# A change to a kernel

A Trainium2 kernel in raw Bass. Each change is traced through the code before it is run; then its result is given, and at the end why.

## The inputs

From the reference program:

~~~python
D_MODEL = 1024
BATCH = 1
SEQ = 512
DEPTH = 1
N_Q_HEADS = 16
N_KV_HEADS = 2
HEAD_DIM = 64
Q_PER_KV = N_Q_HEADS // N_KV_HEADS
WINDOW = 128
BLOCK = 128
ROPE_THETA = 500000.0
ROPE_DIM = HEAD_DIM // 4
ATTN_W = N_Q_HEADS * HEAD_DIM
KV_W = N_KV_HEADS * HEAD_DIM
CONV_CH = D_MODEL
CONV_WIDTH = 31
D_FF = 2816
PLE_DIM = 256
EPS = 1e-6
NEG_INF = -1e30
SPLIT_SIZES = (ATTN_W, KV_W, KV_W, 2 * CONV_CH, 2 * D_MODEL)
D_IN = sum(SPLIT_SIZES)
CHUNK = 64
MIX_WIDTH = D_MODEL
POOL_WIDTH = MIX_WIDTH // 2
POOL_WINDOWS = (2, 4, 8, 16)
POOL_GROUPS = len(POOL_WINDOWS)
POOL_GROUP_DIM = POOL_WIDTH // POOL_GROUPS
DN_WIDTH = MIX_WIDTH - POOL_WIDTH
DN_HEADS = 4
DN_HEAD_DIM = DN_WIDTH // DN_HEADS
CONV_K = 4
IN_COLS = POOL_WIDTH + 4 * DN_WIDTH + 2 * DN_HEADS
MEM_LEN = 256
XA_HEADS = 4
XA_HEAD_DIM = D_MODEL // XA_HEADS
D_FF_2 = 4 * D_MODEL
_drawn_inputs = setup_inputs
def setup_inputs(seed=0):
    out = dict(first_inputs(seed))
    for name, value in second_inputs(seed + 1).items():
        if name != "x":
            out[name + "_2"] = value
    return out
def setup_inputs(seed=0):
    import zlib
    import numpy as np
    out = dict(_drawn_inputs(seed))
    spreads = {}
    factors = {'q_norm': 8.0,
     'k_norm': 8.0,
     'sinks': 8.0,
     'dw_b': 4.417,
     'conv_ln_g': 2.899,
     'conv_ln_b': 8.0,
     'ffn2_norm': 2.922,
     'ple_gate_norm': 5.893,
     'a_log_2': 3.201,
     'dt_bias_2': 8.0,
     'dn_out_norm_g_2': 4.824,
     'norm_xattn_g_2': 8.0,
     'mem_norm_g_2': 8.0,
     'norm_mlp_g_2': 7.014}
    for name, (base, spread) in spreads.items():
        noise = np.random.default_rng([zlib.crc32(name.encode()), seed]).standard_normal(out[name].shape)
        drawn = base * np.exp(spread * noise) if base else spread * noise
        out[name] = __import__('jax').numpy.asarray(drawn.astype(out[name].dtype))
    for name, factor in factors.items():
        out[name] = (out[name] * factor).astype(out[name].dtype)
    return out
~~~

## The kernel

This version passes the check below. Parts that the changes do not touch are left out, as marked.

~~~python
import numpy as np
T, D = 512, 1024
EPS = 1e-6
NHEAD, NKV = 16, 2
DFF, DFF2, MEM = 2816, 4096, 256
DNH = 4
NEG = -1e30
def gain_layout():
    out, at = {}, 0
    for name, n in (("ffn1_norm", 8), ("mix_norm", 8), ("q_norm", 1), ("k_norm", 1), ("sinks", 16),
                    ("dw_w", 248), ("dw_b", 8), ("conv_ln_g", 8), ("conv_ln_b", 8), ("ffn2_norm", 8),
                    ("ple_norm", 8), ("ple_gate_norm", 8), ("norm_mix_g_2", 8), ("pool_scale_2", 4),
# ... lines 13 to 68 left out
    def tick(self, kind, *names, by=1):
        kind = f"{self.tag}_{kind}"
        self.count[kind] = self.count.get(kind, 0) + by
        for name in names:
            assert name not in self.book.new, name
            self.book.new[name] = kind, self.count[kind]
        return self.sem(kind), by
    def wait_ge(self, *name):
        if self.book.known is None:
            return
        kind, value = self.book.known[name]
        if self.met.get(kind, 0) < value:
            self.met[kind] = value
            self.e.wait_ge(self.sem(kind), value)
def build(nc, io, book, plan):
# ... lines 84 to 88 left out
    MUL, ADD, SUB = ALU.mult, ALU.add, ALU.subtract
    GL, GN = gain_layout()
    ctx = ExitStack()
    with ctx:
# ... lines 93 to 95 left out
        def at(name, off, shape, dt=F32):
            n = 2 if dt == BF16 else 4
            for s in shape[1:]:
                n *= s
            assert base + off + n <= limit, (name, base + off + n - limit)
            return nc.alloc_sbuf_tensor_at(name, shape, dt, offset=base + off)
# ... lines 102 to 109 left out
        RAWS, WS = 3, 3
        x = glob("x", [128, 8, T])
        Hh, Hl = glob("Hh", [128, 8, T], F32R), glob("Hl", [128, 8, T], F32R)
# ... lines 113 to 118 left out
        cg = glob("cg", [128, 260])
        gains = glob("gains", [128, GN])
        small = glob("small", [128, 512])
        CB = cursor[0]
        c1 = at("c1", CB, [128, 1152])
        maskB = at("maskB", CB + 4608, [128, 256], BF16)
        identB = at("identB", CB + 5120, [128, 128], BF16)
        c2 = at("c2", CB, [128, 1088])
        PB = CB + 5376
        ident, ones, epsc = cg[:, 0:128], cg[:, 128:256], cg[:, 256:257]
        perm, ropeC, ropeS = c1[:, 0:128], c1[:, 128:640], c1[:, 640:1152]
        inclT = c2[:, 0:128]
        banks = [ctx.enter_context(nc.psum_tensor(f"ps{i}", [128, T], F32)) for i in range(8)]
        A_hi = {t: [at(f"{t}Ah{i}", PB + 32768 * i, [128, 8, T], F32R) for i in range(2)] for t in ("f1", "f2", "f3")}
        A_lo = {t: [at(f"{t}Al{i}", PB + 32768 * i + 16384, [128, 8, T], F32R) for i in range(2)] for t in ("f1", "f2", "f3")}
        aol, mg = at("aol", PB, [128, 8, T], F32R), at("mg", PB + 16384, [128, 8, T])
        upad = at("upad", PB + 32768, [128, 8, 544])
# ... lines 136 to 143 stand in the diff
        rq = at("rq", QB + 45056, [128, 160])
        sgb = at("sgb", PB + 70656, [128, 8, T])
        moh, mol = at("moh", PB + 32768, [128, 8, T], F32R), at("mol", PB + 16384, [128, 8, T], F32R)
        raw2 = [at(f"raw2{i}", PB + 65536 + 4096 * i, [128, 1024]) for i in range(2)]
        hi2 = at("hi2", PB + 73728, [128, 1024], F32R)
        lo2 = [at(f"lo2{i}", PB + 77824 + 4096 * i, [128, 1024], F32R) for i in range(2)]
        early = ("w_in", "attn_proj", "conv_proj")
# ... lines 151 to 185 left out
        vm = ph2("vm", [128, 2, D])
# ... lines 187 to 192 left out
        def cols(name, n):
            if name not in small_at:
                small_at[name] = small_next[0]
                small_next[0] += n
                assert small_next[0] <= 512
            return small[:, small_at[name]:small_at[name] + n]
        def gcol(name, j=0, n=1):
            a = GL[name][0] + j
            return gains[:, a:a + n]
        out_r = io["out"].rearrange("(j p) t -> p j t", p=128)
        x_r = io["x"].rearrange("(j p) t -> p j t", p=128)
        make = lambda kind: ctx.enter_context(nc.semaphore(f"s_{kind}"))
        pieces, ends, held_by, bank_of, starts_at = [], {}, {}, {}, [0]
        ring = list(range(8))
# ... lines 207 to 213 stand in the diff
            return [i for i in range(len(plan)) if is_early(i)]
        def early_at(i):
            a = 131072 * (i - early_pieces()[0])
            return lo_d[a:a + 131072].rearrange("(p f) -> p f", p=128)
        def ps(key):
            return banks[bank_of[key]]
# ... lines 220 to 232 left out
        def tensor_program(pe):
            e = pe.e
            def take(key, pin=False):
                b = ring.pop(0)
                if not pin:
                    ring.append(b)
                bank_of[key] = b
                if b in held_by:
                    pe.wait_ge("free", held_by[b])
                held_by[b] = key
                return banks[b]
            def piece(name, row, nk, cols, width=128):
# ... lines 245 to 248 left out
                lo = wlo[i % WS][:, :].rearrange("p (k c) -> p k c", c=width)
                return i, h, lo
            def gemm(key, name, row, nk, cols, xh, xl, xn, k0=0, n=T, part=None, pin=False):
                if part != "last":
                    take(key, pin or part == "first")
                out = ps(key)[:, 0:n]
                k = 0
                while k < nk:
                    m = min(8, nk - k)
                    i, h, lo = piece(name, row + k, m, cols)
                    pe.wait_ge("whi", i)
                    for kk in range(m):
                        at_ = k0 + k + kk
                        pe.wait_ge("hi", xn, at_)
                        pe.wait_ge("lo", xn, at_)
                        a, c = xh[:, at_, 0:n], xl[:, at_, 0:n]
                        e.matmul(out, h[:, kk, :], a, start=part != "last" and k + kk == 0, stop=False)
                        e.matmul(out, h[:, kk, :], c, start=False, stop=False)
                        pe.wait_ge("wlo", i)
                        done = part != "first" and k + kk == nk - 1
                        ins = e.matmul(out, lo[:, kk, :], a, start=False, stop=done)
                    ins.then_inc(*pe.tick("gemm", ("piece", i), *([("gemm", key)] if k + m == nk and part != "first" else [])))
                    k += m
                if part == "last":
                    ring.append(bank_of[key])
                ends[(*key, "first") if part == "first" else key] = len(pieces)
# ... lines 275 to 278 left out
            def spread(key, c, up, pin=False):
                b = take(("R", key), pin)
                pe.wait_ge(*up)
                for k in range(c.shape[1]):
                    ins = e.matmul(b[:, 128 * k:128 * k + 128], c[:, k:k + 1].to_broadcast([128, 128]), ident, start=True, stop=True)
                ins.then_inc(*pe.tick("spread", ("spread", key)))
            def norm_columns(name, nb=4):
                b = take(("cols", name))
                pe.wait_ge("ld", "cg")
# ... lines 288 to 305 left out
            ffn("f1", "f1", Hh, Hl, "ffn1_wgu", "ffn1_wdown", True, [nothing, lambda: norm_columns("f1"), lambda: norm_R("f1")])
            def gated(j, part):
                gemm(("ca" if part == 0 else "cb", j), "w_in", 0, 8, [(1280 + 1024 * part + 128 * j, 128)], Hh, Hl, "mix", pin=part == 0)
# ... lines 309 to 311 left out
            norm_columns("mix")
            gated(0, 1)
            norm_R("mix")
# ... lines 315 to 317 left out
            gemm("v", "w_in", 0, 8, [(1152, 128)], Hh, Hl, "mix")
            ssq, ssk = take("ssq", pin=True), take("ssk", pin=True)
            pe.wait_ge("ld", "c1")
            def rope_stats(tile):
                s, g = scr[3 + tile % 2], scr[tile % 2]
                pe.wait_ge("rope_sq", tile)
                for b in range(4):
                    into = ssk[:, 2 * b:2 * b + 2] if tile == 0 else ssq[:, 16 * b + 2 * tile - 2:16 * b + 2 * tile]
                    ins = e.matmul(into, s[:, 128 * b:128 * b + 128], cg[:, 257:259], start=True, stop=True)
                ins.then_inc(*pe.tick("sums", ("rope_ss", tile)))
                b2 = take(("perm", tile))
# ... lines 329 to 335 stand in the diff
                    for b in range(4):
                        ins = e.transpose(bv[:, 128 * b:128 * b + 128], scr[2][:, 128 * b:128 * b + 128], ident)
# ... lines 338 to 351 stand in the diff
                if what == "ga":
                    gemm(("ga", j), "w_in", 0, 8, [(3328 + 128 * j, 128)], Hh, Hl, "mix")
                elif what == "gb":
                    gate_b(j)
                else:
                    gated(j, what == "cb")
            filler(*fill[0])
# ... lines 359 to 397 stand in the diff
            scores(1)
            pe.wait_ge("vp")
            for i in range(len(groups)):
# ... lines 401 to 404 left out
                if i + 2 < len(groups):
                    scores(i + 2)
            pv(len(groups) - 1)
            gate_b(2)
            for j in range(8):
                gemm(("ap", j), "attn_proj", 0, 8, [(128 * j, 128)], aoh, aol, "ao")
                if j == 2:
                    take(("cols", "ln"))
                    pe.wait_ge("conv_sum")
                    columns("ln", acc, ps(("cols", "ln")))
                if j == 3:
                    spread("ln_mu", cols("mu", 4), ("mu",))
                if j == 6:
                    b = take(("cols", "lnv"))
                    pe.wait_ge("sum", "lnv", 7)
                    columns("lnv", acc, b)
                if j == 7:
                    spread("ln_r", cols(("r", "lnv"), 4), ("r", "lnv"))
# ... lines 423 to 475 left out
            for b in range(4):
                sl = slice(128 * b, 128 * b + 128)
# ... lines 478 to 487 left out
            def chunk(h):
                bg = take(("bg", h))
                e.matmul(bg[:, :], cg[32:36, 32 + h:33 + h].to_broadcast([4, 128]), grow, start=True, stop=True).then_inc(*pe.tick("rows", ("bg", h)))
                bb = take(("bb", h))
                e.matmul(bb[:, :], cg[0:4, h:h + 1].to_broadcast([4, 128]), brow, start=True, stop=True).then_inc(*pe.tick("rows", ("bb", h)))
                kk, kq = take(("kk", h)), take(("kq", h))
                pe.wait_ge("qk", 4 + h)
                for blk in range(4):
                    sl, sq = slice(128 * blk, 128 * blk + 128), slice(4 + 128 * blk, 132 + 128 * blk)
# ... lines 497 to 499 left out
                for blk in range(4):
                    sl, sq = slice(128 * blk, 128 * blk + 128), slice(4 + 128 * blk, 132 + 128 * blk)
# ... lines 502 to 519 left out
            def level(lv, between=lambda: None):
                for h in range(4):
# ... lines 522 to 524 left out
                    for blk in range(4):
                        sl = slice(128 * blk, 128 * blk + 128)
# ... lines 527 to 561 left out
            def pool_out(g):
# ... lines 563 to 565 left out
                pe.wait_ge("lo", "pool", g)
# ... lines 567 to 569 left out
                e.matmul(b[:, :], wp_l[:, g, :], Hh[:, g, :], start=False, stop=True).then_inc(
# ... lines 571 to 593 left out
            for c in range(4):
# ... lines 595 to 609 left out
                if c < 3:
# ... lines 611 to 614 left out
                    ins.then_inc(*pe.tick("rule", ("kv", c)))
# ... lines 616 to 642 left out
            def v_x(half, between):
                two = [take(("xv", half, 0)), take(("xv", half, 1))]
                for m in range(4):
                    if m in between:
                        between[m]()
                    i, h, lo = piece("w_xv_2", 2 * m, 2, [(512 * half, 512)], 512)
# ... lines 649 to 657 left out
                    ins.then_inc(*pe.tick("gemm", ("piece", i), *([("gemm", ("xv", half))] if m == 3 else [])))
                ends["xv", half] = len(pieces)
            def scores_x(h):
                two = [take(("xs", h, 0)), take(("xs", h, 1))]
# ... lines 662 to 718 left out
        def sync_program(sp):
# ... lines 720 to 723 left out
            def weights(upto):
                for i in range(before.get("at", 0), min(upto, len(plan))):
# ... lines 726 to 733 left out
                    if is_early(i):
                        sp.wait_ge("kept", i)
                        sp.wait_ge("piece", i - WS)
                        e.dma_start(wlo[i % WS][:, 0:n].bitcast(F32), early_at(i)).then_inc(*sp.tick(f"lo{i % WS}", ("wlo", i), by=16))
                    before["at"] = i + 1
            def keep(m):
                i = early_pieces()[m]
                sp.wait_ge("lo2", m)
                e.dma_start(early_at(i), lo2[m % 2][:, :].bitcast(F32)).then_inc(*sp.tick(f"kept{m % 2}", ("kept", i), by=16))
# ... lines 743 to 766 left out
            sp.wait_ge("lo", "mo", 7)
# ... lines 768 to 778 left out
        def scalar_program(act):
            e = act.e
            before = {}
            def weights(upto):
                for i in range(before.get("at", 0), min(upto, len(plan))):
# ... lines 784 to 787 left out
                    e.copy(whi[i % WS][:, 0:n], raw[i % RAWS][:, 0:n]).then_inc(*act.tick("whi", ("whi", i)))
# ... lines 789 to 791 left out
            def make_early(n):
                for m in range(before.get("early", 0), min(before.get("early", 0) + n, len(early_pieces()))):
# ... lines 794 to 796 left out
                    e.copy(hi2[:, :], raw2[m % 2][:, :]).then_inc(*act.tick("hi2", ("hi2", m)))
                    before["early"] = m + 1
            def high(dst, src, xn, k, *more):
                e.copy(dst, src).then_inc(*act.tick("hi", ("hi", xn, k), *more))
# ... lines 801 to 805 left out
            def norm_tile(name, gname, j, src, hi, n=T):
                e.activation(hi[:, j, 0:n], src, AF.Copy, scale=gcol(gname, j)).then_inc(*act.tick("hi", ("hi", name, j)))
                squares(name, j, src, n)
            def deviation(key, n, scale, *frees):
                act.wait_ge("cols", key)
                e.activation(cols(("sd", key), n), ps(("cols", frees[0] if frees else key))[:, 0:n], AF.Sqrt, bias=epsc, scale=scale).then_inc(
                    *act.tick("sd", ("sd", key), ("free", ("cols", frees[0] if frees else key))))
            def norm_R(name, prev, n=T):
                act.wait_ge("spread", name)
                if prev:
                    act.wait_ge("R_done", prev)
                e.copy(Rt[:, 0:n], ps(("R", name))[:, 0:n]).then_inc(*act.tick("R", ("R", name), ("free", ("R", name))))
# ... lines 818 to 843 left out
            e.dma_start(gains[:, 0:8], io["gains"][:, 0:8]).then_inc(*act.tick("ld_gains", ("ld", "first"), by=16))
# ... lines 845 to 847 left out
            act.wait_ge("ld", "first")
            for j in range(8):
                act.wait_ge("ld", f"x{j}")
                e.activation(Hh[:, j, :], x[:, j, :], AF.Copy, scale=gcol("ffn1_norm", j)).then_inc(*act.tick("hi", ("hi", "f1", j)))
# ... lines 852 to 856 left out
            act.wait_ge("ld", "gains")
            act.wait_ge("ld", "cg")
# ... lines 859 to 862 left out
                norm_tile("mix", "mix_norm", j, x[:, j, :], Hh)
# ... lines 864 to 878 left out
            e.copy(scr[2][:, :], ps("v")[:, :]).then_inc(*act.tick("v", ("v",), ("free", "v")))
            def rope(tile):
                s, g = scr[3 + tile % 2], scr[tile % 2]
                act.wait_ge("gemm", ("rope", tile))
                if tile >= 2:
                    act.wait_ge("rope_ss", tile - 2)
                e.activation(s[:, :], ps(("rope", tile))[:, :], AF.Square).then_inc(*act.tick("rope_sq", ("rope_sq", tile)))
                if tile >= 2:
                    act.wait_ge("rope", tile - 2)
                e.activation(g[:, :], ps(("rope", tile))[:, :], AF.Copy, scale=gcol("q_norm" if tile else "k_norm")).then_inc(
                    *act.tick("rope_g", ("rope_g", tile), ("free", ("rope", tile))))
            def head_deviation(key, n, at_):
                c = rq[:, at_:at_ + 4 * n]
                act.wait_ge("hd_ss", key)
                e.activation(c, c, AF.Sqrt, bias=epsc, scale=1.0 / 64).then_inc(*act.tick("sd", ("hd_sd", key)))
            for tile in range(9):
                after(("rope", tile))
# ... lines 896 to 917 stand in the diff
                for u in range(2):
                    for par in range(2):
                        h = 2 * u + par
                        b = ps(("sc", i, par))
                        ins = e.activation(P4[:, h, lo:256], b[:, 256 * u + lo:256 * u + 256], AF.Exp, bias=nm[:, h:h + 1],
                                           scale=fac[:, h:h + 1], accum_out=sm[:, h:h + 1])
                        if u == 1:
                            ins.then_inc(*act.tick("soft", ("free", ("sc", i, par)), *([("exp", i)] if par else [])))
                act.wait_ge("es", i)
                e.activation(es, es, AF.Exp).then_inc(*act.tick("soft", ("sink", i)))
                act.wait_ge("rd", i)
                act.wait_ge("exp", i)
                for h in range(4):
# ... lines 931 to 946 stand in the diff
            def filler(what, j):
                after((what, j))
                if what == "cb":
# ... lines 950 to 955 left out
            for i in range(len(groups)):
# ... lines 957 to 960 left out
                if i + 2 < len(groups):
                    soft(i + 2)
            pv(len(groups) - 1)
# ... lines 964 to 969 left out
            def ln_silu(j):
                act.wait_ge("ln", j)
                e.activation(upad[:, j, 32:544], upad[:, j, 32:544], AF.Silu, bias=gcol("conv_ln_b", j), scale=gcol("conv_ln_g", j)).then_inc(*act.tick("silu", ("c", j)))
# ... lines 973 to 980 left out
            for j in range(8):
                after(("ap", j))
                if j == 2:
                    act.wait_ge("cols", "ln")
                    e.activation(cols("mu", 4), ps(("cols", "ln"))[:, 0:4], AF.Copy, scale=1.0 / D).then_inc(*act.tick("sd", ("mu",), ("free", ("cols", "ln"))))
# ... lines 986 to 1000 left out
            for j in range(8):
                after(("cp", j))
                act.wait_ge("m", j)
                act.wait_ge("lo", "c", 7)
# ... lines 1005 to 1074 left out
            def qk_deviation(key, last):
                act.wait_ge("cols", ("qk", last))
                e.activation(cols(("sd", key), 16), ps(("cols", key))[:, 0:16], AF.Sqrt, bias=epsc, scale=1.0).then_inc(
# ... lines 1078 to 1099 left out
            e.activation(a2, a2, AF.Exp, scale=-1.0).then_inc(*act.tick("ab", ("ab2",)))
# ... lines 1101 to 1118 left out
            e.copy(tc[:, 0:16], ps("bt2")[:, 0:16]).then_inc(*act.tick("tc", ("tc0",), ("free", "bt2")))
            e.copy(tc[:, 16:48], ps("bt")[:, 0:32]).then_inc(*act.tick("tc", ("tc1",)))
# ... lines 1121 to 1127 left out
            def chunk(h):
# ... lines 1129 to 1135 left out
                e.activation(flat(Xm, h), flat(Xm, h), AF.Exp, scale=-1.0).then_inc(*act.tick("decay", ("decay", h)))
# ... lines 1137 to 1148 left out
            def turn_T(lv):
                for h in range(4):
# ... lines 1151 to 1153 left out
                    e.copy(flat(Tm, h), ps(("tt", lv, h))[:, :]).then_inc(*act.tick("Tm", ("Tm", lv, h), ("free", ("tt", lv, h))))
            def level(lv):
                for h in range(4):
# ... lines 1157 to 1159 left out
                    e.copy(flat(Xm, h), ps(("ix", lv, h))[:, :]).then_inc(*act.tick("Xm", ("Xm", lv, h), ("free", ("ix", lv, h))))
# ... lines 1161 to 1188 left out
            def pool_out(g):
                act.wait_ge("gemm", ("po", g))
                act.wait_ge("pl", 3)
                e.activation(scr[po[g]][:, :], ps(("po", g))[:, :], AF.Copy, scale=gcol("pool_scale_2", g)).then_inc(
# ... lines 1193 to 1263 left out
            def v_x(half):
                act.wait_ge("gemm", ("xv", half))
                act.wait_ge("r", "mem")
                for a in range(2):
                    e.activation(vm[:, a, 512 * half:512 * half + 512], ps(("xv", half, a))[:, :], AF.Copy,
                                 scale=cols(("r", "mem"), 2)[:, a:a + 1]).then_inc(
# ... lines 1270 to 1334 left out
        def vector_program(dve):
            e = dve.e
            before = {}
            def weights(upto):
# ... lines 1339 to 1348 left out
            def make_early(n):
                for m in range(before.get("early", 0), min(before.get("early", 0) + n, len(early_pieces()))):
                    dve.wait_ge("raw2", m)
                    dve.wait_ge("hi2", m)
                    if m >= 2:
                        dve.wait_ge("kept", early_pieces()[m - 2])
# ... lines 1355 to 1358 left out
            def low(dst, src, hi, xn, k, *more):
                dve.wait_ge("hi", xn, k)
                e.tensor_tensor(dst, src, hi.bitcast(F32), SUB).then_inc(*dve.tick("lo", ("lo", xn, k), *more))
# ... lines 1362 to 1366 left out
            def low_scaled(name, gname, j, src, hi, lo, n=T):
                dve.wait_ge("hi", name, j)
                e.scalar_tensor_tensor(out=lo[:, j, 0:n], in0=src, scalar=gcol(gname, j), in1=hi[:, j, 0:n].bitcast(F32), op0=MUL, op1=SUB).then_inc(
# ... lines 1370 to 1380 left out
            def glu(tag, f, rest=lambda: None, final=False):
                b = next(i for i in range(len(f0[tag])) if f < f0[tag][i] + blocks[tag][i])
                s, k = scr[f % 3], f - f0[tag][b]
                dve.wait_ge("R", tag)
# ... lines 1385 to 1396 left out
            def add_down(tag, b, j, scale):
# ... lines 1398 to 1401 left out
                e.scalar_tensor_tensor(out=xj, in0=ps((tag, "d", b, j))[:, :], scalar=scale, in1=xj, op0=MUL, op1=ADD).then_inc(
                    *dve.tick("x", ("x", tag, b, j), ("free", (tag, "d", b, j))))
            dve.wait_ge("ld", "first")
# ... lines 1405 to 1410 left out
            dve.wait_ge("ld", "cg")
            dve.wait_ge("ld", "gains")
# ... lines 1413 to 1425 left out
                        norm_tile("mix", "mix_norm", j, x[:, j, :], Hh, Hl)
            conv_at = [0]
            def conv(n):
                for at_ in range(conv_at[0], min(conv_at[0] + n, 248)):
# ... lines 1430 to 1439 left out
                    if k == 30 and j % 2:
                        dve.wait_ge("conv", j, 30)
                        if j == 1:
                            dve.wait_ge("cols", "mix")
# ... lines 1444 to 1450 left out
            def gate(j):
                s = scr[j % 3] if j < 4 else scr[3 + j % 2]
                dve.wait_ge("R", "mix")
# ... lines 1454 to 1465 left out
            e.tensor_copy(identB[:, :], ident).then_inc(*dve.tick("mask", ("identB",)))
# ... lines 1467 to 1469 left out
            e.tensor_copy(maskB[:, :], P8[:, 0, :]).then_inc(*dve.tick("mask", ("maskB",)))
# ... lines 1471 to 1480 left out
            dve.wait_ge("kept", early_pieces()[-1])
            c4 = {"k": (rq[:, 0:8].rearrange("p (b h) -> p b h", b=4), 2), "q": (rq[:, 16:80].rearrange("p (b h) -> p b h", b=4), 16)}
            nsinks = rq[:, 80:96]
            def rope(tile):
                g, r = scr[tile % 2], scr[2]
                dst = q[:, tile - 1, :] if tile else kr[:, :]
                dve.wait_ge("perm", tile)
                if tile == 0:
                    dve.wait_ge("vt")
                else:
                    dve.wait_ge("rope", tile - 1)
                e.tensor_tensor(r[:, :], ropeS, ps(("perm", tile))[:, :], MUL).then_inc(*dve.tick("rope", ("rope_r", tile), ("free", ("perm", tile))))
                e.tensor_tensor(g[:, :], g[:, :], ropeC, MUL).then_inc(*dve.tick("rope", ("rope_c", tile)))
                dve.wait_ge("rope_c", tile)
                e.tensor_tensor(dst, g[:, :], r[:, :], ADD).then_inc(*dve.tick("rope", ("rope", tile)))
            def head_norm(key, ss):
                c, n = c4[key]
                rb = cols(("r", "mix"), 4).unsqueeze(2).to_broadcast([128, 4, n])
                e.tensor_tensor(c, rb, ps(ss)[:, 0:4 * n].rearrange("p (b h) -> p b h", b=4), MUL).then_inc(*dve.tick("head", ("hd0", key), ("free", ss)))
                dve.wait_ge("hd0", key)
                e.tensor_tensor(c, c, rb, MUL).then_inc(*dve.tick("head", ("hd_ss", key)))
                dve.wait_ge("hd_sd", key)
                at_ = {"k": 0, "q": 16}[key]
                e.reciprocal(rq[:, at_:at_ + 4 * n], rq[:, at_:at_ + 4 * n]).then_inc(*dve.tick("head", ("hd1", key)))
                dve.wait_ge("hd1", key)
                e.tensor_tensor(c, c, rb, MUL).then_inc(*dve.tick("head", ("hd", key)))
            for tile in range(9):
                after(("rope", tile))
                conv(5)
                if tile:
                    rope(tile - 1)
# ... lines 1512 to 1525 stand in the diff
                times_R(sgb[:, j, :], ps(("gb", j))[:, :], "gate", *names)
            def filler(what, j):
                after((what, j))
# ... lines 1529 to 1537 left out
            rope(8)
            dve.wait_ge("rope_ss", 8)
            head_norm("q", "ssq")
            q4 = c4["q"][0]
            dve.wait_ge("hd", "q")
# ... lines 1543 to 1552 stand in the diff
                    dve.wait_ge("q8")
                    dve.wait_ge("nsinks")
                for par in range(2):
                    ins = e.tensor_reduce(m2[:, :, par], ps(("sc", i, par))[:, :].rearrange("p (u k) -> p u k", u=2)[:, :, lo:256], AX.X, ALU.max)
                ins.then_inc(*dve.tick("soft", ("mx", i)))
                dve.wait_ge("mx", i)
                e.tensor_tensor(mx, mx, q4[:, n, h0:h0 + 4], MUL).then_inc(*dve.tick("soft", ("mx2", i)))
                dve.wait_ge("mx2", i)
                e.scalar_tensor_tensor(out=nm, in0=mx, scalar=-1.0, in1=nsinks[:, h0:h0 + 4], op0=MUL, op1=ALU.min).then_inc(*dve.tick("soft", ("nm", i)))
                dve.wait_ge("nm", i)
                e.tensor_tensor(es, nm, gcol("sinks", h0, 4), ADD).then_inc(*dve.tick("soft", ("es", i)))
                conv(5)
                dve.wait_ge("exp", i)
                dve.wait_ge("sink", i)
                e.tensor_tensor(sm, sm, es, ADD).then_inc(*dve.tick("soft", ("den", i)))
# ... lines 1568 to 1575 stand in the diff
                    *dve.tick("lo", *names))
            soft(0)
            filler(*fill[1])
            soft(1)
            for i in range(len(groups)):
# ... lines 1581 to 1583 left out
                if i + 2 < len(groups):
                    soft(i + 2)
            pv(len(groups) - 1)
# ... lines 1587 to 1590 left out
            mu_bank = lambda: ps(("R", "ln_mu"))[:, :]
            def center(j):
                dve.wait_ge("spread", "ln_mu")
# ... lines 1594 to 1596 left out
                names = [("xc", j)] + ([("free", ("R", "ln_mu"))] if j == 7 else [])
                e.tensor_tensor(upad[:, j, 32:544], upad[:, j, 32:544], mu_bank(), SUB).then_inc(*dve.tick("ln", *names))
            def ln_r(j):
                u = upad[:, j, 32:544]
                dve.wait_ge("spread", "ln_r")
                names = [("ln", j)] + ([("free", ("R", "ln_r"))] if j == 7 else [])
                e.tensor_tensor(u, u, ps(("R", "ln_r"))[:, :], MUL).then_inc(*dve.tick("ln", *names))
# ... lines 1604 to 1652 left out
            for j in range(8):
# ... lines 1654 to 1656 left out
                dve.wait_ge("sq", "mix", j)
# ... lines 1658 to 1667 left out
            def unit(j):
                names = [("e", j)] + ([("free", ("R", "e"))] if j == 7 else [])
                dve.wait_ge("spread", "e")
                dve.wait_ge("sq", "e", 7)
                e.scalar_tensor_tensor(out=eb[:, j, :], in0=eb[:, j, :], scalar=gcol("ple_norm", j), in1=ps(("R", "e"))[:, :], op0=MUL, op1=MUL).then_inc(
# ... lines 1673 to 1690 left out
            def gate_sig(j):
                names = [("pg_r", j), ("free", ("pg", j))] + ([("R_done", "gate")] if j == 7 else [])
                dve.wait_ge("R", "gate")
# ... lines 1694 to 1716 left out
            def conv4_in(i):
                dve.wait_ge("R", "mix2")
# ... lines 1719 to 1735 left out
            def unit_qk(i):
                sc = 128.0 ** -0.5 if i < 4 else 1.0
                dve.wait_ge("spread", ("qk", i))
                e.scalar_tensor_tensor(out=qkv[:, i, 4:516], in0=qkv[:, i, 4:516], scalar=sc, in1=ps(("R", ("qk", i)))[:, :], op0=MUL, op1=MUL).then_inc(
# ... lines 1740 to 1772 left out
            for c in range(4):
                sl = slice(128 * c, 128 * c + 128)
# ... lines 1775 to 1778 left out
            e.tensor_tensor(dv, gv[:, :, 127:128].to_broadcast([4, 4, 128]), gv, SUB).then_inc(*dve.tick("ab", ("drow",)))
# ... lines 1780 to 1851 left out
            def pool(g):
                w = 2 << g
                two, sh = (scr[4], scr[5]), 1
# ... lines 1855 to 1939 left out
            def on_unit(c):
                s3 = scr[4 + c % 2][:, :].rearrange("p (h c) -> p h c", h=4)
                sl = slice(128 * c, 128 * c + 128)
# ... lines 1943 to 1949 left out
                dve.wait_ge("spread", ("on", c))
                dve.wait_ge("on_z", c)
                e.tensor_tensor(scr[4 + c % 2][:, :], scr[4 + c % 2][:, :], ps(("R", ("on", c)))[:, :], MUL).then_inc(
# ... lines 1953 to 1956 left out
                e.tensor_tensor(Ydl[:, :, sl], s3, Ydh[:, :, sl].bitcast(F32), SUB).then_inc(*dve.tick("lo", ("ydl", c), *names))
            def new_state(c):
                cur, nxt = St[c % 2], St[(c + 1) % 2]
                dve.wait_ge("kv", c)
                if c == 0:
                    dve.wait_ge("lo", "pool", 3)
                    dve.wait_ge("hi", "pool", 3)
                    ins = e.tensor_copy(nxt[:, :, :], ps(("kv", c))[:, :].rearrange("p (h c) -> p h c", h=4))
# ... lines 1965 to 1969 left out
                                                     in1=ps(("kv", c))[:, 128 * h:128 * h + 128], op0=MUL, op1=ADD)
                ins.then_inc(*dve.tick("St", ("St", c + 1), ("free", ("kv", c))))
# ... lines 1972 to 1998 left out
            def k_x(j):
                names = [("kT", j), ("free", ("xk", j))] + ([("R_done", "mem")] if j == 7 else [])
                dve.wait_ge("R", "mem")
# ... lines 2002 to 2070 left out
            def sqrelu(f):
                b, s, v = f // 8, scr[2 * (f % 2)], scr[1]
                dve.wait_ge("R", "f3")
# ... lines 2074 to 2096 left out
            dve.wait_ge("spread", "last")
            dve.wait_ge("sq", "last", 7)
            for j in range(8):
                xj = x[:, j, :]
                e.scalar_tensor_tensor(out=xj, in0=xj, scalar=gcol("final_norm_g_2", j), in1=ps(("R", "last"))[:, :], op0=MUL, op1=MUL).then_inc(
                    *dve.tick("out", ("out", j)))
        def pool_program(pool):
# ... lines 2104 to 2111 stand in the diff
            e.memset(up[:, :, 0:16], 0.0).then_inc(*pool.tick("zero", ("up1",)))
            pool.wait_ge("ld", "c2")
            for h in range(4):
                pool.wait_ge("a0", h)
                e.tensor_tensor(aT[:, h, :, :], aT[:, h, :, :], inclT.unsqueeze(1).to_broadcast([128, 4, 128]), MUL).then_inc(*pool.tick("aT", ("aT", h)))
# ... lines 2117 to 2136 left out
def declare(nc, arrays):
    from concourse import mybir
    io = {n: nc.dram_tensor(f"in_{n}", a, mybir.dt.float32, kind="ExternalInput").ap() for n, a in arrays.items()}
    io["out"] = nc.dram_tensor("out_0", (D, T), mybir.dt.float32, kind="ExternalOutput").ap()
    return io
def kernel(**inputs):
# ... lines 2143 to 2146 left out
    GL, GN = gain_layout()
    gains = np.zeros((128, GN), np.float32)
    for n, (c, k) in GL.items():
        v = a[n]
        if n in ("q_norm", "k_norm"):
# ... lines 2152 to 2158 stand in the diff
            gains[:, c:c + k] = v[0].reshape(4, 12, 128).transpose(2, 1, 0).reshape(128, k)
        elif n in ("dt_bias_2", "a_log_2"):
            gains[32:36, c] = v[0]
        else:
            gains[:, c:c + k] = v.reshape(k, 128).T
    shapes = {"x": (D, T), "p": (256, T), "mem": (D, MEM), "cg": glob.shape, "c1": c1.shape, "c2": c2.shape, "mask": mask.shape, "gains": gains.shape}
    first = Book(None)
# ... lines 2166 to 2171 stand in the diff
        got = [np.zeros((rows.shape[0], n), np.float32) if f is None else rows[:, f:f + n] for f, n in c["cols"]]
        piece = got[0] if len(got) == 1 else np.concatenate(got, axis=1)
        w.append(piece.reshape(c["nk"], 128, c["width"]).transpose(1, 0, 2).ravel())
    w = np.concatenate(w)
    nc = bacc.Bacc("TRN2", target_bir_lowering=False, num_devices=1)
    build(nc, declare(nc, {**shapes, "w": w.shape}), Book(first), plan)
    arrays = {"x": a["x"][0].T, "p": a["p"][0, 0].T, "mem": a["mem_2"][0].T, "cg": glob, "c1": c1, "c2": c2, "mask": mask, "gains": gains, "w": w}
    r = run_bass_kernel_spmd(nc, [{f"in_{n}": np.ascontiguousarray(v) for n, v in arrays.items()}], core_ids=[0])
    return np.ascontiguousarray(r.results[0]["out_0"].T)[None]
~~~

## The check

Each version is built for the chip and then run in the instruction-level simulator with its race detector on. The run must end, and the outputs must be finite and agree with the reference within bounds. A version can fail by a data race, a semaphore race, a deadlock, NaN or inf, wrong values, a read of memory that it has not written, or a refusal by the build. The simulator fills memory that was never written with NaN and refuses most reads of bytes that still belong to an earlier tile.

## Change 1, to the kernel above

~~~diff
--- before.py
+++ after.py
@@ -136,8 +136,8 @@
         cacc = [at(f"cacc{i}", PB + 50176 + 2048 * i, [128, T]) for i in range(2)]
         QB = PB + 54272
         q, aoh = at("q", QB, [128, 8, T]), at("aoh", QB, [128, 8, T], F32R)
-        kd = at("kd", QB + 16384, [128, 2, T])
-        vp = at("vp", QB + 20480, [128, 4, 2, 2, 128])
+        kd = at("kd", QB + 16384, [128, T])
+        vp = at("vp", QB + 18432, [128, 4, 128])
         P8 = at("P8", QB + 28672, [128, 8, 256])
         PT = at("PT", QB + 36864, [128, 2, 2, 4, 128])
         kr = at("kr", QB + 36864, [128, T])
@@ -207,7 +207,7 @@
         blocks = {"f1": (8, 8, 6), "f2": (8, 8, 6), "f3": (8, 8, 8, 8)}
         f0 = {t: [sum(b[:i]) for i in range(len(b))] for t, b in blocks.items()}
         fill = [(w, j) for j in range(4, 8) for w in ("ca", "cb")] + [("ga", j) for j in range(8)] + [("gb", 0), ("gb", 1)]
-        groups = [(n, kv, pr) for n in range(4) for kv in range(2) for pr in range(2)]
+        groups = [(n, g) for n in range(4) for g in range(4)]
         def is_early(i):
             return plan[i]["name"] in early
         def early_pieces():
@@ -329,7 +329,7 @@
                 pe.wait_ge("rope_g", tile)
                 e.matmul(b2[:, :], perm, g[:, :], start=True, stop=True).then_inc(*pe.tick("perm", ("perm", tile)))
             for tile in range(9):
-                gemm(("rope", tile), "w_in", 0, 8, [(128 * (tile - 1) if tile else 1024, 128)], Hh, Hl, "mix")
+                gemm(("rope", tile), "w_in", 0, 8, [(64 * (tile - 1), 64), (448 + 64 * tile, 64)] if tile else [(1024, 128)], Hh, Hl, "mix")
                 if tile == 0:
                     bv = take("vt")
                     pe.wait_ge("v")
@@ -338,14 +338,13 @@
                     ins.then_inc(*pe.tick("turn", ("vt",)))
                 if tile:
                     rope_stats(tile - 1)
-                if tile == 6:
-                    for kv in range(2):
-                        spread(("k", kv), rq[:, 0:8].rearrange("p (b h) -> p b h", b=4)[:, :, kv], ("hd", "k"))
-                        b = take(("kr", kv))
-                        pe.wait_ge("rope", 0)
-                        for half in range(2):
-                            ins = e.matmul(b[64 * half:64 * half + 64, :], cg[:, 64 * kv:64 * kv + 64], kr[:, :], start=True, stop=True)
-                        ins.then_inc(*pe.tick("perm", ("kr", kv)))
+                if tile == 4:
+                    b = take(("R", "k"))
+                    pe.wait_ge("hd", "k")
+                    for k in range(4):
+                        for kv in range(2):
+                            ins = e.matmul(b[64 * kv:64 * kv + 64, 128 * k:128 * k + 128], rq[:, 2 * k + kv:2 * k + kv + 1].to_broadcast([128, 64]), ident, start=True, stop=True)
+                    ins.then_inc(*pe.tick("spread", ("spread", "k")))
             def gate_b(j):
                 gemm(("gb", j), "w_in", 0, 8, [(4352 + 128 * j, 128)], Hh, Hl, "mix")
             def filler(what, j):
@@ -359,39 +358,40 @@
             rope_stats(8)
             ring.extend([bank_of["ssq"], bank_of["ssk"]])
             def scores(i):
-                n, kv, pr = groups[i]
+                n, g = groups[i]
                 lo = 128 if n == 0 else 0
                 two = [take(("sc", i, 0)), take(("sc", i, 1))]
                 pe.wait_ge("maskB")
-                pe.wait_ge("kd", kv)
+                pe.wait_ge("kd")
                 for u in range(2):
-                    pe.wait_ge("rope", 1 + kv * 4 + 2 * pr + u)
-                for par in range(2):
-                    e.matmul(two[par][:, :].rearrange("p (u k) -> p u k", u=2)[:, :, lo:256], identB[:, :],
+                    pe.wait_ge("rope", 1 + 2 * g + u)
+                for kv in range(2):
+                    e.matmul(two[kv][:, :].rearrange("p (u k) -> p u k", u=2)[:, :, lo:256], identB[:, :],
                              maskB[:, lo:256].unsqueeze(1).to_broadcast([128, 2, 256 - lo]), start=True, stop=False)
                 for u in range(2):
-                    for par in range(2):
-                        ins = e.matmul(two[par][:, 256 * u + lo:256 * u + 256], q[64 * par:64 * par + 64, kv * 4 + 2 * pr + u, 128 * n:128 * n + 128],
-                                       kd[64 * par:64 * par + 64, kv, 128 * (n - 1) + lo:128 * (n + 1)], start=False, stop=u == 1)
+                    for kv in range(2):
+                        ins = e.matmul(two[kv][:, 256 * u + lo:256 * u + 256], q[64 * kv:64 * kv + 64, 2 * g + u, 128 * n:128 * n + 128],
+                                       kd[64 * kv:64 * kv + 64, 128 * (n - 1) + lo:128 * (n + 1)], start=False, stop=u == 1)
                 ins.then_inc(*pe.tick("scores", ("sc", i)))
             def turn(i):
-                n, kv, pr = groups[i]
+                n, g = groups[i]
                 pe.wait_ge("pr", i)
                 for kb in range(1 if n == 0 else 0, 2):
                     b = take(("tr", i, kb))
-                    for par in range(2):
+                    for kv in range(2):
                         for u in range(2):
-                            o = 256 * par + 128 * u
-                            ins = e.transpose(b[:, o:o + 128], P8[:, 4 * pr + 2 * u + par, 128 * kb:128 * kb + 128], ident)
+                            o = 256 * kv + 128 * u
+                            ins = e.transpose(b[:, o:o + 128], P8[:, 4 * (i % 2) + 2 * u + kv, 128 * kb:128 * kb + 128], ident)
                     ins.then_inc(*pe.tick("turn", ("tr", i, kb)))
             def pv(i):
-                n, kv, pr = groups[i]
+                n, g = groups[i]
                 b = take(("pv", i))
-                todo = [(kb, par) for kb in range(1 if n == 0 else 0, 2) for par in range(2)]
-                for a, (kb, par) in enumerate(todo):
+                first = 1 if n == 0 else 0
+                for kb in range(first, 2):
                     pe.wait_ge("pt", i, kb)
-                    ins = e.matmul(b[:, 0:256], vp[:, n - 1 + kb, kv, par, :], PT[:, kb, par, 2 * pr:2 * pr + 2, :].rearrange("p a c -> p (a c)"),
-                                   start=a == 0, stop=a == len(todo) - 1)
+                    for kv in range(2):
+                        ins = e.matmul(b[64 * kv:64 * kv + 64, 0:256], vp[:, n - 1 + kb, 64 * kv:64 * kv + 64],
+                                       PT[:, kb, kv, 2 * (i % 2):2 * (i % 2) + 2, :].rearrange("p a c -> p (a c)"), start=kb == first, stop=kb == 1)
                 ins.then_inc(*pe.tick("pv", ("pv", i)))
             scores(0)
             filler(*fill[1])
@@ -896,22 +896,19 @@
                 rope(tile)
                 if tile == 0:
                     act.wait_ge("vt")
-                    act.wait_ge("vp0")
                     act.wait_ge("r", "mix")
+                    act.wait_ge("kept", early_pieces()[-1])
                     for b in range(4):
-                        for par in range(2):
-                            ins = e.activation(vp[:, b, :, par, 64 * par:64 * par + 64],
-                                               ps("vt")[:, 128 * b:128 * b + 128].rearrange("p (h d) -> p h d", h=2), AF.Copy,
-                                               scale=cols(("r", "mix"), 4)[:, b:b + 1])
+                        ins = e.activation(vp[:, b, :], ps("vt")[:, 128 * b:128 * b + 128], AF.Copy, scale=cols(("r", "mix"), 4)[:, b:b + 1])
                     ins.then_inc(*act.tick("v", ("vp",), ("free", "vt")))
                 if tile == 2:
                     head_deviation("k", 2, 0)
             def soft(i):
-                n, kv, pr = groups[i]
+                n, g = groups[i]
                 lo = 128 if n == 0 else 0
                 nm, sm, es, rd = (cols((w, i % 4), 4) for w in ("nm", "sm", "es", "rd"))
-                fac = rq[:, 16:80].rearrange("p (b h) -> p b h", b=4)[:, n, 8 * kv + 4 * pr:8 * kv + 4 * pr + 4]
-                P4 = P8[:, 4 * pr:4 * pr + 4, :]
+                fac = rq[:, 16:80].rearrange("p (b h) -> p b h", b=4)[:, n, 4 * g:4 * g + 4]
+                P4 = P8[:, 4 * (i % 2):4 * (i % 2) + 4, :]
                 act.wait_ge("nm", i)
                 if i >= 2:
                     act.wait_ge("tr", i - 2, 1)
@@ -931,16 +928,16 @@
                     ins = e.activation(P4[:, h, lo:256], P4[:, h, lo:256], AF.Copy, scale=rd[:, h:h + 1])
                 ins.then_inc(*act.tick("soft", ("pr", i)))
             def turn(i):
-                n, kv, pr = groups[i]
+                n, g = groups[i]
                 if i >= 2:
                     act.wait_ge("pv", i - 2)
                 for kb in range(1 if n == 0 else 0, 2):
                     act.wait_ge("tr", i, kb)
-                    e.copy(PT[:, kb, :, 2 * pr:2 * pr + 2, :], ps(("tr", i, kb))[:, :].rearrange("p (h a c) -> p h a c", h=2, a=2)).then_inc(
+                    e.copy(PT[:, kb, :, 2 * (i % 2):2 * (i % 2) + 2, :], ps(("tr", i, kb))[:, :].rearrange("p (h a c) -> p h a c", h=2, a=2)).then_inc(
                         *act.tick("pt", ("pt", i, kb), ("free", ("tr", i, kb))))
             def pv(i):
-                n, kv, pr = groups[i]
-                j = 4 * kv + 2 * pr
+                n, g = groups[i]
+                j = 2 * g
                 act.wait_ge("pv", i)
                 names = [("ao_hi", i)] + [("hi", "ao", j + a) for a in range(2) if n == 3]
                 e.copy(aoh[:, j:j + 2, 128 * n:128 * n + 128], ps(("pv", i))[:, 0:256].rearrange("p (j c) -> p j c", j=2)).then_inc(*act.tick("hi", *names))
@@ -1512,14 +1509,9 @@
                 if tile == 2:
                     dve.wait_ge("rope_ss", 0)
                     head_norm("k", "ssk")
-                if tile == 7:
-                    for kv in range(2):
-                        dve.wait_ge("spread", ("k", kv))
-                        dve.wait_ge("kr", kv)
-                        e.tensor_copy(kd[:, kv, :], ps(("kr", kv))[:, :]).then_inc(*dve.tick("head", ("kd0", kv), ("free", ("kr", kv))))
-                        dve.wait_ge("kd0", kv)
-                        e.tensor_tensor(kd[:, kv, :], kd[:, kv, :], ps(("R", ("k", kv)))[:, :], MUL).then_inc(
-                            *dve.tick("head", ("kd", kv), ("free", ("R", ("k", kv)))))
+                if tile == 5:
+                    dve.wait_ge("spread", "k")
+                    e.tensor_tensor(kd[:, :], kr[:, :], ps(("R", "k"))[:, :], MUL).then_inc(*dve.tick("head", ("kd",), ("free", ("R", "k"))))
             def gate_b(j):
                 names = [("gb_r", j), ("free", ("gb", j))] + ([("R_done", "mix")] if j == 7 else [])
                 dve.wait_ge("gemm", ("gb", j))
@@ -1543,10 +1535,10 @@
             e.tensor_scalar(q4, q4, 0.125, None, MUL).then_inc(*dve.tick("head", ("q8",)))
             e.tensor_scalar(nsinks, gcol("sinks", 0, 16), -1.0, None, MUL).then_inc(*dve.tick("head", ("nsinks",)))
             def soft(i):
-                n, kv, pr = groups[i]
+                n, g = groups[i]
                 lo = 128 if n == 0 else 0
                 mx, nm, sm, es, rd = (cols((w, i % 4), 4) for w in ("mx", "nm", "sm", "es", "rd"))
-                h0 = 8 * kv + 4 * pr
+                h0 = 4 * g
                 m2 = mx.rearrange("p (u a) -> p u a", a=2)
                 dve.wait_ge("sc", i)
                 if i == 0:
@@ -1568,8 +1560,8 @@
                 dve.wait_ge("den", i)
                 e.reciprocal(rd, sm).then_inc(*dve.tick("soft", ("rd", i)))
             def pv(i):
-                n, kv, pr = groups[i]
-                j, sl = 4 * kv + 2 * pr, slice(128 * n, 128 * n + 128)
+                n, g = groups[i]
+                j, sl = 2 * g, slice(128 * n, 128 * n + 128)
                 names = [("free", ("pv", i))] + [("lo", "ao", j + a) for a in range(2) if n == 3] + [("ao", i)]
                 dve.wait_ge("ao_hi", i)
                 e.tensor_tensor(aol[:, j:j + 2, sl], ps(("pv", i))[:, 0:256].rearrange("p (j c) -> p j c", j=2), aoh[:, j:j + 2, sl].bitcast(F32), SUB).then_inc(
@@ -2104,8 +2096,6 @@
             e = pool.e
             pool.wait_ge("gemm", last_down("f1"))
             e.memset(upad[:, :, 0:32], 0.0).then_inc(*pool.tick("zero", ("up0",)))
-            pool.wait_ge("kept", early_pieces()[-1])
-            e.memset(vp[:, :, :, :, :], 0.0).then_inc(*pool.tick("zero", ("vp0",)))
             pool.wait_ge("gemm", ("pg", 7))
             pool.wait_ge("x", "pg", 7)
             e.memset(qkv[:, :, 0:4], 0.0).then_inc(*pool.tick("zero", ("qkv0",)))
@@ -2152,7 +2142,7 @@
             gains[0:64, c] = v[0]
             gains[64:128, c] = v[0]
         elif n == "sinks":
-            gains[:, c:c + k] = v[0][None, :]
+            gains[:, c:c + k] = v[0].reshape(2, 8).T.ravel()[None, :]
         elif n == "dw_w":
             gains[:, c:c + k] = v[0].reshape(31, 8, 128).transpose(2, 1, 0).reshape(128, k)
         elif n == "conv_w_2":
@@ -2166,6 +2156,7 @@
     nc = bacc.Bacc("TRN2", target_bir_lowering=False, num_devices=1)
     plan = build(nc, declare(nc, {**shapes, "w": (1 << 27,)}), first, None)
     weights = {n: a[n].reshape(-1, a[n].shape[-1]) for n in {c["name"] for c in plan}}
+    weights["attn_proj"] = weights["attn_proj"].reshape(2, 8, 64, D).transpose(1, 0, 2, 3).reshape(D, D)
     w = []
     for c in plan:
         rows = weights[c["name"]][128 * c["row"]:128 * (c["row"] + c["nk"])]
~~~

### Trace

1. The diff, hunk by hunk.
- Layout: `kd` becomes [128, T] at QB+16384. `vp` becomes [128, 4, 128] at QB+18432 (it was 8192 bytes at QB+20480).
- `groups` becomes (n, g), 16 entries. `fill` is unchanged at 18 entries.
- PE rope: each q tile takes two 64-column slices. The `("kr", kv)` matmuls and two spreads become one bank `("R", "k")` at tile 4.
- PE scores, turn, pv: the kv halves sit on partitions 0-63 and 64-127. P8 and PT slots go by `i % 2`.
- ACT: `vp` is written whole, with a `kept` wait in place of `vp0`. soft, turn and pv are re-indexed.
- DVE: `kd` is one multiply at tile 5. soft and pv are re-indexed.
- Pool: the `vp` memset and its `kept` wait go.
- Host: sinks and `attn_proj` rows are permuted.

2. Head pairing. Tile 1 reads columns 0-63 and 448+64=512 up to 575, heads 0 and 8. Tile 5 reads 256 and 768, heads 4 and 12. Tile 8 reads 448 and 960, heads 7 and 15. The host loop slices each `c["cols"]` entry and concatenates them, giving width 128. So `q[:, j]` holds head j below partition 64 and head 8+j above it, and kv head 0 serves the lower half, as `kd[64 * kv:...]` requires.

3. Per-head statistics. `rope_stats` puts tile t in columns `16*b + 2*t - 2` and the next, so column 2j+kv is head 8kv+j. For group g, u and kv, the slot is h = 2u+kv and the column is 4g+2u+kv = 2(2g+u)+kv. `reshape(2, 8).T.ravel()` puts sink 8kv+j at 2j+kv, which agrees. `fac` and `q4[:, n, h0:h0 + 4]` with h0=4g agree too.

4. Output rows. pv puts kv on partitions 64kv, with column blocks j=2g+u. `reshape(2, 8, 64, D).transpose(1, 0, 2, 3)` makes row block j head j followed by head 8+j. The projection matches. The group index on `ao_hi` and `("hi", "ao", j + a)` covers j 0..7 at n=3, that is i=12..15.

5. The key spread. Does DVE have kr and the statistics ready? PE at tile 4 waits `("hd", "k")`, ticked by DVE in its tile 2 pass. DVE multiplies at tile 5 after `("spread", "k")`. `kr` is written by `rope(0)`, and `rope(1)` already waited `("rope", 0)` on DVE. The matmul has lhsT [128, 64] broadcast from `rq` column 2k+kv and writes partitions 64kv: column tiles 0 and 64, in different quadrants, so each `start=True` clears only its own quadrants' bits. The one PSUM operand of the multiply is legal. The bank is freed by the multiply's tick, under the key `("R", "k")` that `take` used.

6. Removed names. `("kr", kv)`, `("kd", kv)`, `("k", kv)` and `vp0` have no printed wait left. PE waits `kd`, ticked as `("kd",)`; the names match.

7. pv accumulation. For n=0 only kb=1 runs, with start and stop both true. For n=1, kb=0 starts and kb=1 stops, per kv. The two groups share a bank but lie on partitions 0-63 and 64-127; the Trainium skill's PSUM page says that groups in different quadrants of one bank are independent. This is sound.

8. Bytes under the new `kd` and `vp` before use. QB = PB+54272, so `kd` is PB+70656..72704 and `vp` is PB+72704..74752. They lie on `raw2[1]` (69632..73728) and `hi2` (73728..77824). ACT waits `kept` of the last early piece before writing `vp`; that store follows the last `lo2`, whose inputs are `raw2` and `hi2`. DVE waits the same before its rope section. The early writers are ordered.

9. Bytes after use. `sgb = at("sgb", PB + 70656, [128, 8, T])` starts at QB+16384, 2048 bytes per j. So `sgb[:, 0, :]` is exactly the new `kd`, and `sgb[:, 1, :]` is QB+18432..20480, exactly the new `vp`. Before, `sgb` 0 and 1 lay on `kd`, while `vp` lay on `sgb` 2 to 5. Who writes `sgb` 1, and when? `gate_b(1)` on DVE: it waits `("gemm", ("gb", 1))`, then runs `times_R(sgb[:, j, :], ps(("gb", j))[:, :], ...)`.

10. Position of gb 1. `fill` ends `("gb", 0), ("gb", 1)`, indices 16 and 17. `fill[0]` and `fill[1]` are issued before the group loop. The loop's filler lines are left out, but 16 groups and 16 remaining fillers leave one per trip, and `gate_b(2)` comes explicitly after the last `pv` on PE. That puts gb 0 at i=14 and gb 1 at i=15.

11. `kd` against gb 0. The last `scores` is scores(15), issued at trip 13. DVE's soft(15) waits `("sc", 15)` at trip 13, before gb 0. Ordered.

12. `vp` against gb 1. PE's `pv(len(groups) - 1)` stands after the loop and reads `vp[:, 2]` and `vp[:, 3]` (n=3, kb 0 and 1). It waits only `("pt", 15, kb)` from ACT. The gb 1 gemm precedes it on PE, so the semaphore that DVE waits on can be reached while pv(15) has not run. DVE's own wait for the end of pv(15) is `("ao_hi", 15)`, inside DVE's `pv(15)`, which also comes after the loop. Thus DVE's write of all 2048 bytes of `vp` has no order with PE's read. For gb 2 onward the gemm follows pv(15) on PE, the fence that used to protect `vp`; moving `vp` under slot 1 loses it.

13. Could `times_R` or the unseen filler hold the write back? The printed `gate_b` waits for no pv. A wait for pv(15) inside the gb 1 filler would have had no purpose in the old layout, where slot 1 held only dead keys. The bodies are left out, so this stays the one reservation.

14. PT and P8. `kr` shares PT's first bytes; ACT first writes PT after `tr(0)`, which follows scores(0) and `kd`. `P4` by `i % 2` is guarded by `("tr", i - 2, 1)`, and PT by `("pv", i - 2)`. Both hold.

15. Weighing. The arithmetic, permutations and new spread all hold. The fault is `sgb[:, 1, :]` written by DVE over `vp` while PE's pv(15) still has to read it, with no semaphore between them. The detector should report it; corrupted values would be only the later consequence. A data race is forecast.

Verdict before the run: it fails with a data race (chance of passing: 6 in 100).

### Result

The version failed with a data race.

~~~text
RaceCondition: Single-core race (core 0)
WRITE(sgb_101) without proper synchronization with prior op READ(vp_96) which is PE instruction #2782, but this WRITE is only synchronized with PE instructions through #2769.
Prior Instruction I-3420 :  PE Matmult wait:S[s_act_pt]>=27 out=[dt.float32@ps3_set:[[512, 64], [1, 256]]] in=[dt.float32@PT_98_set+256:[[2048, 128], [1, 256]], dt.float32@vp_96_set+256:[[512, 128], [1, 64]]] start_tensor_calc=True stop_tensor_calc=False tile_size=(128, 64) tile_position=(0, 0) 
Current Instruction I-16509 : DVE TensorTensor wait:S[s_pe_gemm]>=104 out=[dt.float32@sgb_101_set+512:[[4096, 128], [1, 512]]] in=[dt.float32@ps5_set:[[512, 128], [1, 512]], dt.float32@Rt_68_set:[[512, 128], [1, 512]]] op=AluOpType.mult  update:S[s_dve_gate]++1
~~~

## Trying a fix

Step 12 found this. `sgb_101_set+512` is slot 1; the reader, `vp_96_set+256` behind `s_act_pt` 27 of 28, is pv(15)'s kb 0, kv 0 matmul. DVE's `s_pe_gemm>=104` fences only #2769, before #2782. `vp` needs a slot whose gemm follows pv(15): slot 2.

~~~diff
--- before.py
+++ after.py
@@ -138,5 +138,5 @@
         q, aoh = at("q", QB, [128, 8, T]), at("aoh", QB, [128, 8, T], F32R)
         kd = at("kd", QB + 16384, [128, T])
-        vp = at("vp", QB + 18432, [128, 4, 128])
+        vp = at("vp", QB + 20480, [128, 4, 128])
         P8 = at("P8", QB + 28672, [128, 8, 256])
         PT = at("PT", QB + 36864, [128, 2, 2, 4, 128])
~~~

The 2048 bytes of `vp` become exactly `sgb[:, 2, :]`; `gate_b(2)` on PE follows pv(15), and DVE waits for its gemm before writing. The range lies inside the old `vp` and, among early buffers, only on `hi2`, which the `kept` wait covers. `kd` stays on slot 0, already passed by the detector. No space or count changes. Later code, notably the permuted projection, has not been reached; its arithmetic agrees on paper. Chance of passing: 92 in 100.

The patched version passed the check.

The pass confirms that DVE's write of slot 2 over `vp` is ordered behind pv(15)'s read and that the later code, the permuted `attn_proj` included, holds in the simulator; it was not run on a chip. The patch cures the fault by placement and adds no wait. It gives up only the adjacency of `kd` and `vp`; the new head pairing and key spread stay. Slots 3 to 5 also lie inside the old `vp` and should serve for the same reason, but they were not tried, and the lines that place their gemms are left out.

## Why change 1 failed

The deciding rule, from the message and the code: a wait on an earlier PE instruction orders nothing that PE issues after it. Before the change `vp` lay on slots 2 to 5, whose gemms follow the last pv; by the Trainium skill's TensorE page matmuls complete in program order, so those waits covered the read. A chip would be exposed too: DVE may overwrite values that PE still has to read.

The trace in hindsight. Step 12 decided it, with step 9's byte count; the message confirms both.

One false step. Step 12: "It waits only `("pt", 15, kb)` from ACT". `pv` also calls `take(("pv", i))`, which waits `free` for the bank's previous holder. That wait can hold the read back and does not order the DVE write after it.

Step 10's placement of gb 0 and gb 1 rested on left-out filler lines. The message settles that slot 1's write knows PE only to before pv(15), which also closes step 13's reservation about an unseen wait. The patched version's pass bears out steps 2 to 4 on the arithmetic.

To carry over. When a buffer is moved within a region that another buffer later reuses slice by slice, recompute which slice now covers it. Then check that the slice writer's waits, directly or through another engine, can be met only once the last read has ended.
